# A change to a kernel

A Trainium2 kernel in Tile for eight cores. Each change is traced through the code before it is run; then its result is given, and at the end why.

## The inputs

From the reference program:

~~~python
D_MODEL = 1024
BATCH = 1
SEQ = 512
DEPTH = 2
N_MIXERS = 4
EXPAND = 2
D_INNER = EXPAND * D_MODEL
NORM_EPS = 1e-6
ROPE_THETA = 10000.0
Q_BLOCK = 128
A_HEADS = 16
A_HEAD_DIM = D_INNER // A_HEADS
A_IDX_HEADS = 16
A_IDX_DIM = 64
A_TOPK_MAX = 256
A_SPLITS = (A_HEADS * A_HEAD_DIM, A_HEAD_DIM, A_HEAD_DIM, A_IDX_HEADS * A_IDX_DIM, A_IDX_DIM, A_IDX_HEADS, D_INNER)
B_HEADS = 16
B_HEAD_DIM = D_INNER // B_HEADS
B_CONFIGS = ((128, 1), (512, 4), (2048, 16))
C_HEADS = 8
C_QK_DIM = D_MODEL // C_HEADS
C_V_DIM = D_INNER // C_HEADS
C_CHUNK = 128
C_SPLITS = (C_HEADS * C_QK_DIM, C_HEADS * C_QK_DIM, D_INNER, D_INNER)
D_HEADS = 16
D_K_DIM = D_INNER // D_HEADS
D_V_DIM = D_INNER // D_HEADS
D_CHUNK = 64
kernel_name = "hybrid_dsa_dilated_retnet_hgrn2_trunk"
_drawn_inputs = setup_float32
def setup_float32(seed: int = 0) -> dict:
    key = jax.random.key(0)
    ks = jax.random.split(key, 13)
    a_cols = sum(A_SPLITS)
    c_cols = sum(C_SPLITS)
    na, nb_, nc, nd = (_n_layers_of(m) for m in range(N_MIXERS))
    def w(k, shape, fan_in):
        return jax.random.normal(k, shape, jnp.float32) * (fan_in ** -0.5)
    return {
        "x": jax.random.normal(ks[0], (BATCH, SEQ, D_MODEL), jnp.float32),
        "norm_g": 1.0 + 0.02 * jax.random.normal(ks[1], (DEPTH, D_MODEL), jnp.float32),
        "final_g": 1.0 + 0.02 * jax.random.normal(ks[2], (D_MODEL,), jnp.float32),
        "a_w_in": w(ks[3], (na, D_MODEL, a_cols), D_MODEL),
        "a_w_out": w(ks[4], (na, D_INNER, D_MODEL), D_INNER),
        "b_w_in": w(ks[5], (nb_, D_MODEL, 4 * D_INNER), D_MODEL),
        "b_w_out": w(ks[6], (nb_, D_INNER, D_MODEL), D_INNER),
        "c_w_in": w(ks[7], (nc, D_MODEL, c_cols), D_MODEL),
        "c_w_out": w(ks[8], (nc, D_INNER, D_MODEL), D_INNER),
        "d_w_in": w(ks[9], (nd, D_MODEL, 4 * D_INNER), D_MODEL),
        "d_w_out": w(ks[10], (nd, D_INNER, D_MODEL), D_INNER),
        "hgrn_lb_logits": 0.5 * jax.random.normal(ks[11], (DEPTH, D_INNER), jnp.float32),
    }
def setup_float32(seed=0):
    import zlib
    import numpy as np
    out = dict(_drawn_inputs(seed))
    spreads = {}
    factors = {'norm_g': 4.63, 'final_g': 2.786}
    for name, (base, spread) in spreads.items():
        noise = np.random.default_rng([zlib.crc32(name.encode()), seed]).standard_normal(out[name].shape)
        drawn = base * np.exp(spread * noise) if base else spread * noise
        out[name] = __import__('jax').numpy.asarray(drawn.astype(out[name].dtype))
    for name, factor in factors.items():
        out[name] = (out[name] * factor).astype(out[name].dtype)
    return out
def setup_inputs():
    return {k: jnp.asarray(v).astype(jnp.bfloat16) for k, v in setup_float32(0).items()}
~~~

## The kernel

This version passes the check below. Parts that the changes do not touch are left out, as marked.

~~~python
import numpy as np
import ml_dtypes
import concourse.bass as bass
from concourse import mybir
from concourse.libnrt import ArmIdentity
from concourse.kernels.custom_comms.operand import get_peer_info
F32 = mybir.dt.float32
F16 = mybir.dt.float16
BF = mybir.dt.bfloat16
ALU = mybir.AluOpType
ACT = mybir.ActivationFunctionType
AX = mybir.AxisListType
G = [list(range(8))]
ET = mybir.EngineType
ENG = {ET.PE, ET.Activation, ET.DVE, ET.Pool}
NR = 5
WS = 1024.0
def input_shard_spec():
    return {}
def _tables():
    f = (10000.0 ** (-np.arange(0, 128, 2) / 128.0)).astype(np.float32)
    t = np.arange(512).astype(np.float32)
    ang = (t[:, None] * f[None, :]).astype(np.float32)
    c = np.cos(ang.astype(np.float64)).astype(np.float32)
    s = np.sin(ang.astype(np.float64)).astype(np.float32)
    ci, si = c[:, ::2] / WS, s[:, ::2] / WS
    own = np.zeros((8, 64, 244), np.float32)
    qrot = np.zeros((8, 128, 2, 64), np.float32)
# ... lines 29 to 79 left out
def kernel(tc, ins, outs):
    nc = tc.nc
    V, S, P, T, Q = nc.vector, nc.scalar, nc.gpsimd, nc.tensor, nc.sync
# ... lines 83 to 89 left out
    with tc.sbuf_pool(name="sb", bufs=1) as sb, tc.sbuf_pool(name="wk", bufs=2) as wk, \
            tc.psum_pool(name="ps", bufs=6) as ps, tc.psum_pool(name="pacc", bufs=2) as pacc:
        def bank(shape=(128, 512), dt=F32, name="p"):
            return ps.tile(list(shape), dt, tag="p", name=name)
        def abank(shape=(128, 512), dt=F32, name="o"):
            return pacc.tile(list(shape), dt, tag="o", name=name)
        share = {"fa0": "xin", "fa1": "xin1x", "wikf": "sz1x", "q1": "wq", "q2": "wz", "sz1": "zz", "th": "iqrot", "hgd0": "sqj", "hgd1": "wiqf",
                 "sz": "xT", "Sr": "iqd", "Sl": "xin", "hgF": "iqb", "h2s": "hs", "Sm": "iqa", "Sa": "iqb", "below": "iqb", "r1": "sz1x", "rz": "iqr", "fo": "xo",
                 "cs": "qd", "vT1": "qst", "v1": "zd", "htok": "wq", "h2": "zz", "zh": "iqa", "th1": "sz1x", "poz": "iqr", "qh10": "kall", "pTa": "xin1", "pTb": "wkv",
                 "m0": "wik", "m1": "wikh", "m2": "wikl", "xg": "xoh", "e00": "xoh", "e01": "iqh", "e10": "iql", "e11": "vall",
                 "qh00": "W2", "qh11": "kc", "oz10": "mb", "oz11": "cm",
                 "self_": "wiq", "qsw": "iqr", "iqp": "wiqh", "iqsw": "xin", "qr": "wiql", "oz": "wiq", "b1": "zst"}
        def st(shape, dt, name):
            return sb.tile(list(shape), dt, name=name, tag=share.get(name, name))
        def gate(tile_ap, dep_ap):
            P.tensor_copy(tile_ap, dep_ap)
        idb = st([128, 128], BF, "idb")
# ... lines 107 to 118 left out
        wq = st([128, 8, 256], BF, "wq")
        wz = st([128, 8, 256], BF, "wz")
        S.dma_start_transpose(out=gT[:].unsqueeze(1), in_=ins["norm_g"][:, :].rearrange("l (k p) -> (l k) p", p=128))
        pid = Q.partition_id()
        own_x = x.rearrange("(i c) d -> c i d", c=8)[bass.ds(pid, 1), :, :].rearrange("c i d -> (c i) d")
# ... lines 124 to 140 left out
        wrm = st([128, 512], F16, "wrm")
        def warm(n):
            pw = bank()
            for _ in range(n):
                T.matmul(pw[:], ones16[:], wrm[:], start=True, stop=True)
# ... lines 146 to 154 left out
        wiql = st([128, 8, 128], F16, "wiql")
        wiqf = st([128, 8, 128], F32, "wiqf")
        wikf = st([128, 8, 80], F32, "wikf")
        wikh = st([128, 8, 80], F16, "wikh")
        wikl = st([128, 8, 80], F16, "wikl")
        with tc.manual_schedule(engines=ENG | {ET.SP}):
            P.memset(ones16[:], 1.0)
            P.memset(wrm[:], 0.0)
            P.memset(mhalf[:], -0.5)
            P.memset(onesf[:], 1.0)
            P.memset(onesb[:], 1.0)
            warm(11)
            pxo = bank([128, 8, 64], BF)
            for k in range(8):
                T.transpose(pxo[:, k, :], xo[:, k * 128:(k + 1) * 128], idb[0:64, 0:64])
            warm(3)
            V.tensor_copy(gf[:].rearrange("p l k -> p (l k)"), gT[:])
            V.tensor_scalar(gs[:], gf[:, 0, :], WS, None, ALU.mult)
            hf = (slice(0, 4), slice(4, 8))
            for e in hf:
                for t in range(2):
                    V.tensor_tensor(wiqf[:, e, :].rearrange("p k (t h j) -> p k t h j", t=2, h=2)[:, :, t, :, :],
                                    wiq[:, e, :].rearrange("p k (h t j) -> p k t h j", h=2, t=2)[:, :, t, :, :],
                                    gs[:, e].unsqueeze(2).unsqueeze(3).to_broadcast([128, 4, 2, 32]), ALU.mult)
                S.copy(wiqh[:, e, :], wiqf[:, e, :])
            S.copy(xoT[:], pxo[:])
            S.activation(sq[:], xo[:], ACT.Square, accum_out=ssq[:])
            for e in hf:
                V.tensor_tensor(wiql[:, e, :], wiqf[:, e, :], wiqh[:, e, :], ALU.subtract)
            V.tensor_scalar(ms[:], ssq[:], 1.0 / 1024, 1e-6, ALU.mult, ALU.add)
            P.tensor_copy(idf[:], idb[0:64, 0:64])
            P.tensor_copy(id16[:], idb[:])
            P.tensor_tensor(rst[:], ms[:], mhalf[0:64, :], ALU.pow)
            V.tensor_tensor(wikf[:], wik[:], gs[:].unsqueeze(2).to_broadcast([128, 8, 80]), ALU.mult)
            V.tensor_copy(wikh[:], wikf[:])
            V.tensor_tensor(wikl[:], wikf[:], wikh[:], ALU.subtract)
            P.tensor_tensor(xoh[:], xoT[:], gf[:, 0, :].unsqueeze(2).to_broadcast([128, 8, 64]), ALU.mult)
            iall = st([128, 8, 2, 64], F16, "iall")
            kall = st([128, 8, 64], F16, "kall")
            vall = st([128, 4, 128], F16, "vall")
            iqd = st([128, 2, 8, 64], F16, "iqd")
            ex1 = tc.collective(replica_groups=G, shared_outs=[iall[:], kall[:], vall[:], iqd[:]], sems=4, stream="e1")
            cc = ex1.__enter__()
            ro = st([64, 192], F32, "ro")
            piq = abank()
            for e in hf:
                for j, w_ in enumerate((wiqh, wiql)):
                    for k in range(e.start, e.stop):
                        T.matmul(piq[:], w_[:, k, :], xT[:, k, :], start=(k == 0 and j == 0), stop=(k == 7 and j == 1))
            warm(4)
            pk2 = bank([64, 80])
            n = 0
            for k in range(8):
                for w_ in (wikh, wikl):
                    T.matmul(pk2[:], xoT[:, k, :], w_[:, k, :], start=(n == 0), stop=(n == 15))
                    n += 1
            kst = st([64, 3, 128], F16, "kst")
            P.memset(kst[:, 2, 64:128], 0.0)
            ta = st([128, 512], F32, "iqa")
            tb2 = st([128, 512], F32, "iqb")
            iqsw = st([128, 512], F32, "iqsw")
            c8 = lambda t: t[:].rearrange("p (c i) -> p c i", c=8)
            ci8 = lambda t: t.rearrange("p (i c) -> p c i", c=8)
            S.copy(c8(iqsw)[0:64, :, :], ci8(piq[64:128, :]))
            S.copy(c8(iqsw)[64:128, :, :], ci8(piq[0:64, :]))
            V.tensor_scalar(ro[:], own[:, 0:192], rst[:], None, ALU.mult)
            V.tensor_tensor(c8(ta), ci8(piq[:]), iqrot[:, 0, :].rearrange("p (c i) -> p c i", c=8), ALU.mult)
            P.tensor_tensor(tb2[:], iqsw[:], iqrot[:, 1, :], ALU.mult)
            iwr = st([64, 2, 16], F16, "iwr")
            S.mul(iwr[:, 0, :], pk2[:, 64:80], 1.0 / WS)
            def rope_tok(dst, src, cos, sin, d, nm):
                ta = st([64, 2 * d], F32, nm + "a")
                tb_ = st([64, 2 * d], F32, nm + "b")
                cb = cos.unsqueeze(1).to_broadcast([64, 2, d])
                V.tensor_tensor(ta[:].rearrange("p (t j) -> p t j", t=2), src.rearrange("p (t j) -> p t j", t=2), cb, ALU.mult)
                V.tensor_tensor(tb_[:, 0:d], src[:, d:2 * d], sin, ALU.mult)
                V.tensor_tensor(tb_[:, d:2 * d], src[:, 0:d], sin, ALU.mult)
                V.tensor_tensor(dst[:, 0:d], ta[:, 0:d], tb_[:, 0:d], ALU.subtract)
                V.tensor_tensor(dst[:, d:2 * d], ta[:, d:2 * d], tb_[:, d:2 * d], ALU.add)
            ikr = st([64, 64], F32, "ikr")
            rope_tok(ikr, pk2[:, 0:64], ro[:, 128:160], ro[:, 160:192], 32, "ri")
            V.tensor_copy(kst[:, 1, :].rearrange("p (a j) -> p a j", a=2), ikr[:].unsqueeze(1).to_broadcast([64, 2, 64]))
            V.scalar_tensor_tensor(iwr[:, 1, :], pk2[:, 64:80], 1.0 / WS, iwr[:, 0, :], ALU.mult, ALU.subtract)
            V.tensor_tensor(kst[:, 2, 0:64], ikr[:], kst[:, 1, 0:64], ALU.subtract)
            iqr = st([128, 8, 64], F32, "iqr")
            iqh = st([128, 8, 64], F16, "iqh")
            iql = st([128, 8, 64], F16, "iql")
            V.tensor_tensor(iqh[:], c8(ta), c8(tb2), ALU.add)
            iwm = st([128, 2, 4, 2, 8], F32, "iwm")
            iwp = st([128, 2, 4, 2], F32, "iwp")
            def spread():
                for l in range(2):
                    V.tensor_tensor(iwm[:, l, :, :, :], piw[:, :, 16 * l:16 * l + 16].rearrange("p b (r g) -> p b g r", g=2),
                                    misc[:, 768:776].unsqueeze(1).unsqueeze(1).to_broadcast([128, 4, 2, 8]), ALU.mult)
                V.tensor_reduce(iwp[:], iwm[:], AX.X, ALU.add)
            W2 = st([128, 8, 2, 64], F16, "W2")
            sTb = misc[:, 512:768].rearrange("p (b i) -> p b i", b=4).unsqueeze(2).to_broadcast([128, 4, 2, 64])
            def w2(e):
                P.tensor_tensor(W2[:, :, e, :].rearrange("p (b g) i -> p b g i", b=4), sTb, iwp[:, e, :, :].unsqueeze(3).to_broadcast([128, 4, 2, 64]), ALU.mult)
            warm(4)
            pit = bank([128, 2, 64], F16)
            for a in range(2):
                T.transpose(pit[:, a, :], kst[:, a + 1, :], id16[0:64, 0:64])
            piw = bank([128, 4, 32])
            for b in range(4):
                T.matmul(piw[:, b, :], misc[0:64, b * 128:(b + 1) * 128], iwr[:].rearrange("p l r -> p (l r)"), start=True, stop=True)
            prr = bank([128, 64])
            T.matmul(prr[:], rst[:].to_broadcast([64, 128]), idf[:], start=True, stop=True)
            iT = st([128, 2, 64], F16, "iT")
            S.copy(iT[:], pit[:])
            pk = bank([64, 256])
            for k in range(8):
                T.matmul(pk[:], xoh[:, k, :], wkv[:, k, :], start=(k == 0), stop=(k == 7))
            n0 = cc.remote_dma_broadcast_einops(iall[:], iT[:], remote_sem=cc.sems[3], repeat="R p a i -> S p R a i")
            rrow = st([128, 64], F32, "rrow")
            S.copy(rrow[:], prr[:])
            def do_iql():
                V.tensor_tensor(iqr[:], c8(ta), iqh[:], ALU.subtract)
                V.tensor_tensor(iql[:], iqr[:], c8(tb2), ALU.add)
            tot = 0
            for hl, src in ((0, iqh), (1, iql)):
                if hl:
                    do_iql()
                    spread()
                for t in range(2):
                    tot += cc.remote_dma_broadcast_einops(
                        iqd[hl * 64 + t * 32:hl * 64 + t * 32 + 32, :, :, :], src[t * 64:t * 64 + 64, :, :],
                        remote_sem=cc.sems[2], rearrange="R (h j) S i -> S j h R i", sizes=dict(h=2, j=32))
            gate(wq[0:1, 0, 0:1], iql[0:1, 0, 0:1])
            gate(wz[0:1, 0, 0:1], iql[0:1, 0, 0:1])
            gate(cm[0:1, 0:1], iql[0:1, 0, 0:1])
            Q.dma_start(out=wq[:], in_=aw[:, :, bass.ds(pid * 256, 256)])
            Q.dma_start(out=wz[:], in_=aw[:, :, bass.ds(pid * 256 + 3408, 256)])
            Q.dma_start(out=cm[:], in_=tb["cm"][bass.ds(pid, 1), :, :].rearrange("c i d -> (c i) d"))
            w2(0)
            w2(1)
            cc.wait_inc(cc.sems[3], n0, acquire=[iall[:]])
            cc.wait_inc(cc.sems[2], tot, acquire=[iqd[:]])
            qst = st([128, 2, 8, 64], F16, "qst")
            zst = st([128, 2, 8, 64], F16, "zst")
            qd = st([128, 2, 8, 64], F16, "qd")
            qsw = st([128, 2, 8, 64], F16, "qsw")
            zd = st([128, 8, 2, 64], F16, "zd")
            def proj(w_, dst, h, late=False):
                pq = bank([128, 512])
                for k in range(8):
                    T.matmul(pq[:], wg[:, w_, k, h * 128:(h + 1) * 128], xT[:, k, :], start=(k == 0), stop=(k == 7))
                ev = lambda: S.copy(dst[:, h, :, :], ci8(pq[:]))
                if late:
                    return ev
                ev()
            def a2a(dst, recv, nm):
                with tc.collective(replica_groups=G, shared_outs=[recv[:]], sems=1, stream=nm) as cc:
                    n1 = cc.remote_dma_broadcast_einops(recv[:], dst[:], remote_sem=cc.sems[0], rearrange="R p h S i -> S p R h i")
                    cc.wait_inc(cc.sems[0], n1, acquire=[recv[:]])
            warm(5)
            mb = st([128, 512], BF, "mb")
            P.memset(mb[64:128, :], 0.0)
            def kslot(tile, a, nb, lo=0, hi=128):
                return tile[lo:hi, :, a, :].rearrange("p r (k i) -> p k r i", k=4)[:, 0:nb, :, :]
            iqp = st([128, 2, 4, 8, 16], F16, "iqp")
            for g in range(2):
                V.tensor_copy(iqp[:, g, :, :, :], iqd[:, g, :, :].rearrange("p r (b i) -> p b r i", b=4))
            rope_tok(kst[:, 0, :], pk[:, 0:128], ro[:, 0:64], ro[:, 64:128], 64, "rk")
            vst = st([64, 128], F16, "vst")
            V.tensor_scalar(vst[:], pk[:, 128:256], rst[:], 0.5, ALU.mult, ALU.mult)
            qrs = st([128, 2, 64], F32, "qrs")
            V.scalar_tensor_tensor(qrs[:], qrot[:], 128.0 ** -0.5, rrow[:].unsqueeze(1).to_broadcast([128, 2, 64]), ALU.mult, ALU.mult)
            wo0 = [sb.tile([128, 4, 1024], BF, name="wo0", tag="wo%d" % j) for j in range(4)]
            wl1 = st([128, 8, 4, 256], BF, "wl1")
            rot1 = st([128, 2, 512], F16, "rot1")
            b1 = st([128, 512], F16, "b1")
            gF = st([128, 512], BF, "gF")
            wos = [(j, e) for j in range(4) for e in range(2)]
            def load_wo0(js):
                for j, e in js:
                    Q.dma_start(out=wo0[j][:, e * 2:e * 2 + 2, :], in_=awo[:, j * 4 + e * 2:j * 4 + e * 2 + 2, :])
            xg = st([128, 8, 64], F16, "xg")
            P.tensor_tensor(xg[:], xoT[:], gf[:, 1, :].unsqueeze(2).to_broadcast([128, 8, 64]), ALU.mult)
            idF = st([128, 128], F32, "idF")
            P.tensor_copy(idF[:], idb[:])
            selb = st([128, 4, 2, 128], BF, "selb")
            qr = st([128, 4, 8, 2, 16], F16, "qr")
            selb = st([128, 4, 2, 128], BF, "selb")
            for g in range(2):
                P.tensor_copy(selb[:, :, g, :], misc[:, 0:512].rearrange("p (b q) -> p b q", b=4))
            kc = st([128, 4, 128], F16, "kc")
            def kv_path():
                pkt = bank([128, 64], F16)
                T.transpose(pkt[:], kst[:, 0, :], id16[0:64, 0:64])
                kT = st([128, 64], F16, "kT")
                S.copy(kT[:], pkt[:])
                n1 = cc.remote_dma_broadcast_einops(kall[:], kT[:], remote_sem=cc.sems[0], repeat="R p i -> S p R i")
                n2 = cc.remote_dma_broadcast_einops(vall[:], vst[:], remote_sem=cc.sems[1], repeat="R (k i) f -> S (R i) k f", sizes=dict(k=4, i=16))
                P.tensor_tensor(wg[:, 0, 4:8, :], wq[:, 4:8, :], gf[:, 0, 4:8].unsqueeze(2).to_broadcast([128, 4, 256]), ALU.mult)
                gate(wo0[0][0:1, 0, 0:1], wz[0:1, 0, 0:1])
                load_wo0(wos[:3])
                for k in range(2, 8, 2):
                    P.tensor_tensor(wg[:, 1, k:k + 2, :], wz[:, k:k + 2, :], gf[:, 0, k:k + 2].unsqueeze(2).to_broadcast([128, 2, 256]), ALU.mult)
                cc.wait_inc(cc.sems[0], n1, acquire=[kall[:]])
                cc.wait_inc(cc.sems[1], n2, acquire=[vall[:]])
                ex1.__exit__(None, None, None)
                P.tensor_copy(kc[:].rearrange("p k (r i) -> p k r i", r=8), kall[:].rearrange("p r (k i) -> p k r i", k=4))
            def wq_(ks):
                for k in ks:
                    S.activation(wg[:, 0, k, :], wq[:, k, :], ACT.Copy, scale=gf[:, 0, k:k + 1])
            pscf = abank([128, 512])
            psc = pscf[0:64, :]
            tiles = [(b, g) for b in (3, 2, 1, 0) for g in range(2)]
            rel = {}
            def score(b, g):
                N = 128 * (b + 1)
                pr = bank([128, 512])
                T.matmul(pr[:, 0:N], iqp[:, g, b, :, :], kslot(iall, 0, b + 1), start=True, stop=False)
                T.matmul(pr[:, 0:N], iqp[:, g, b, :, :], kslot(iall, 1, b + 1), start=False, stop=True)
                rh = wk.tile([128, 512], F16, tag="rh", name="rh", bufs=4)
                S.activation(rh[:, 0:N], pr[:, 0:N], ACT.Relu)
                rl = wk.tile([128, 512], F16, tag="rl", name="rl", bufs=4)
                V.scalar_tensor_tensor(rl[:, 0:N], pr[:, 0:N], 0.0, rh[:, 0:N], ALU.max, ALU.subtract)
                rel[(b, g)] = (rh, rl)
            def ssum(n, b, g):
                N = 128 * (b + 1)
                rh, rl = rel[(b, g)]
                for e, r_ in enumerate((rh, rl)):
                    T.matmul(pscf[:, 0:N], W2[:, 2 * b + g, :, :], r_[:, 0:N], start=(n == 0 and e == 0), stop=(n == 7 and e == 1))
            for n in range(11):
                if n < 8:
                    score(*tiles[n])
                    if n == 1:
                        kv_path()
                    if 3 <= n < 7:
                        wq_((n - 3,))
                if n >= 3:
                    ssum(n - 3, *tiles[n - 3])
            Sl = st([64, 512], F32, "Sl")
            S.copy(Sl[:, 128:512], pscf[64:128, 128:512])
            S.copy(Sl[:, 0:128], pscf[64:128, 0:128])
            late = {}
            for k in range(2):
                S.activation(wg[:, 1, k, :], wz[:, k, :], ACT.Copy, scale=gf[:, 0, k:k + 1])
            proj(0, qst, 0)
            late[0] = proj(0, qst, 1, True)
            late[1] = proj(1, zst, 0, True)
            late[2] = proj(1, zst, 1, True)
            warm(16)
            lo = st([64, 1], F32, "lo")
            Sr = st([64, 512], F32, "Sr")
            V.tensor_tensor_reduce(Sr[:], psc, Sl[:], 1.0, 3e38, ALU.add, ALU.min, lo[:])
            Sa = st([64, 512], F32, "Sa")
            hi = st([64, 1], F32, "hi")
            V.tensor_tensor_reduce(Sa[:], Sr[:], cm[:], 1.0, -3e38, ALU.add, ALU.max, hi[:])
            V.tensor_scalar(hi[:], hi[:], lo[:], 1e-30, ALU.subtract, ALU.max)
            inv = st([64, 1], F32, "inv")
            V.reciprocal(inv[:], hi[:])
            nb = st([64, 1], F32, "nb")
            V.tensor_scalar(nb[:], lo[:], inv[:], -1.0, ALU.mult, ALU.mult)
            Sn = st([64, 512], F16, "Sn")
            S.activation(Sn[:], Sa[:], ACT.Relu, scale=inv[:], bias=nb[:])
            Sm = st([64, 512], F32, "Sm")
            q1 = st([128, 2, 8, 64], F32, "q1")
            q2 = st([128, 2, 8, 64], F32, "q2")
            exq = tc.collective(replica_groups=G, shared_outs=[qd[:], qsw[:]], sems=2, stream="e2q")
            ccq = exq.__enter__()
            def sendq(h):
                pat = "R p S i -> S p R i"
                n = ccq.remote_dma_broadcast_einops(qd[:, h, :, :], qst[:, h, :, :], remote_sem=ccq.sems[h], rearrange=pat)
                for c in (0, 64):
                    n += ccq.remote_dma_broadcast_einops(qsw[c:c + 64, h, :, :], qst[64 - c:128 - c, h, :, :], remote_sem=ccq.sems[h], rearrange=pat)
                return n
            def gotq(h, n):
                ccq.wait_inc(ccq.sems[h], n, acquire=[qd[:, h, :, :], qsw[:, h, :, :]])
            def qro(h, a):
                if a < 2:
                    P.tensor_tensor((q1, q2)[a][:, h, :, :], (qd, qsw)[a][:, h, :, :], qrs[:, a, :].unsqueeze(1).to_broadcast([128, 8, 64]), ALU.mult)
                else:
                    P.tensor_tensor(qr[:, :, :, h, :], q1[:, h, :, :].rearrange("p r (b i) -> p b r i", b=4),
                                    q2[:, h, :, :].rearrange("p r (b i) -> p b r i", b=4), ALU.subtract)
            cnt = st([64, NR + 1, 3], F32, "cnt")
            lev = st([64, NR], F32, "lev")
            thrs = st([64, NR + 1, 3], F32, "thrs")
            td = st([64, NR, 3], F32, "td")
            j3 = st([64, 3], F32, "j3")
            junk = [st([64, 512], F16, "junk%d" % e) for e in range(2)]
            junk2 = st([64, 512], F16, "junk2")
            for r in range(NR):
                t_ = own[:, 241:244] if r == 0 else thrs[:, r, :]
                S.activation(junk2[:], Sn[:], ACT.Sign, bias=t_[:, 2:3], scale=-1.0, accum_out=cnt[:, r, 2:3])
                if r in (0, 2, 3):
                    late[max(r - 1, 0)]()
                if r == 0:
                    nlo = st([64, 1], F32, "nlo")
                    P.tensor_scalar(nlo[:], lo[:], -1.0, None, ALU.mult)
                if r == 4:
                    S.activation(Sm[:], Sa[:], ACT.Identity, bias=nlo[:])
                if r == 0:
                    nq = sendq(0)
                    gotq(0, nq)
                    qro(0, 0)
                    nq = sendq(1)
                    qro(0, 1)
                    qro(0, 2)
                    gotq(1, nq)
                    exq.__exit__(None, None, None)
                if r == 3:
                    qro(1, 0)
                    exz = tc.collective(replica_groups=G, shared_outs=[zd[:]], sems=1, stream="e2z")
                    ccz = exz.__enter__()
                    nz = ccz.remote_dma_broadcast_einops(zd[:], zst[:], remote_sem=ccz.sems[0], rearrange="R p h S i -> S p R h i")
                    gate(wo0[1][0:1, 2, 0:1], zst[0:1, 0, 0, 0:1])
                    qro(1, 1)
                    qro(1, 2)
                    ccz.wait_inc(ccz.sems[0], nz, acquire=[zd[:]])
                    exz.__exit__(None, None, None)
                V.tensor_scalar(junk[0][:], Sn[:], t_[:, 0:1], 0.0, ALU.is_lt, ALU.add, accum_out=cnt[:, r, 0:1])
                if r:
                    V.tensor_tensor(td[:, r, :], t_, own[:, 211 + 3 * r:214 + 3 * r], ALU.add)
                V.tensor_scalar(junk[1][:], Sn[:], t_[:, 1:2], 0.0, ALU.is_lt, ALU.add, accum_out=cnt[:, r, 1:2])
                V.scalar_tensor_tensor(j3[:], cnt[:, r, :], 1.0, own[:, 208:211], ALU.mult, ALU.is_le, accum_out=lev[:, r:r + 1])
                V.scalar_tensor_tensor(thrs[:, r + 1, :], own[:, 226 + 3 * r:229 + 3 * r], lev[:, r:r + 1], td[:, r, :] if r else own[:, 211:214], ALU.mult, ALU.add)
            load_wo0(wos[3:])
            for k in range(0, 8, 2):
                for e in range(2):
                    Q.dma_start(out=wl1[:, k + e, :, :], in_=bw[:, k + e, :, bass.ds(pid * 256, 256)])
            Q.dma_start(out=rot1[:], in_=tb["rot1"][:, :, :])
            Q.dma_start(out=b1[:], in_=tb["b1"][:, :])
            for e in range(2):
                Q.dma_start(out=gF[64 * e:64 * e + 64, :], in_=ins["final_g"][512 * e:512 * e + 512].unsqueeze(0).to_broadcast([64, 512]))
            zz = st([128, 16, 64], F32, "zz")
            P.tensor_tensor(zz[:], zd[:].rearrange("p r h i -> p (r h) i"), rrow[:].unsqueeze(1).to_broadcast([128, 16, 64]), ALU.mult)
            up = st([64, 1], F32, "up")
            V.tensor_scalar(up[:], thrs[:, NR, 0:1], 3.0 * 4.0 ** -(NR + 1), None, ALU.add)
            S.activation(junk2[:], Sn[:], ACT.Sign, bias=up[:], scale=-1.0, accum_out=cnt[:, NR, 0:1])
            below = st([64, 512], F32, "below")
            V.scalar_tensor_tensor(below[:], Sn[:], up[:], Sm[:], ALU.is_lt, ALU.mult)
            m8 = st([64, 8], F32, "m8")
            V.max(m8[:], below[:])
            rk = st([64, 1], F32, "rk")
            V.tensor_scalar(rk[:], cnt[:, NR, 0:1], 272.0, 258.0, ALU.min, ALU.max)
            thr = st([64, 1], F32, "thr")
            j8 = st([64, 8], F32, "j8")
            V.scalar_tensor_tensor(j8[:], own[:, 192:200], rk[:], m8[:], ALU.is_equal, ALU.mult, accum_out=thr[:])
            V.tensor_scalar(mb[0:64, :], Sm[:], thr[:], -1e30, ALU.is_lt, ALU.mult)
            th = st([128, 16, 64], F32, "th")
            sz = st([128, 16, 64], F32, "sz")
            def silu():
                S.activation(th[:], zz[:], ACT.Tanh, scale=0.5)
                for sl in (slice(32, 64), slice(0, 32)):
                    P.tensor_tensor(sz[:, :, sl], zz[:, :, sl], th[:, :, sl], ALU.mult)
                    P.tensor_tensor(sz[:, :, sl], sz[:, :, sl], zz[:, :, sl], ALU.add)
            oz = st([128, 16, 64], F16, "oz")
            pSs, pms, dns, dgs, pes, po0 = {}, {}, {}, {}, {}, {}
            def rows0(b):
                N = 128 * (b + 1)
                for g in range(2):
                    pS = bank([128, 512])
                    T.matmul(pS[:, 0:N], qr[:, b, 4 * g:4 * g + 4, :, :], kc[:, 0:b + 1, :], start=True, stop=False)
                    T.matmul(pS[:, 0:N], selb[:, b, g, :], mb[:, 0:N], start=False, stop=True)
                    pSs[(b, g)] = pS
            def soft0(b, mid=None):
                N = 128 * (b + 1)
                pms[b] = wk.tile([128, 2, 512], F16, tag="pm", name="pm", bufs=3)
                dns[b] = wk.tile([128, 2], F32, tag="dn", name="dn", bufs=4)
                for g in range(2):
                    mx = wk.tile([128, 1], F32, tag="mx0", name="mx0", bufs=8)
                    V.tensor_reduce(mx[:], pSs[(b, g)][:, 0:N], AX.X, ALU.max, negate=True)
                    S.activation(pms[b][:, g, 0:N], pSs[(b, g)][:, 0:N], ACT.Exp, bias=mx[:], accum_out=dns[b][:, g:g + 1])
                if mid:
                    mid()
            def diag0(b):
                rd = wk.tile([128, 2], F32, tag="rd", name="rd", bufs=2)
                V.reciprocal(rd[:], dns[b][:])
                dgs[b] = wk.tile([128, 2, 128], F16, tag="dgr", name="dgr", bufs=2)
                for g in range(2):
                    V.tensor_scalar(dgs[b][:, g, :], id16[:], rd[:, g:g + 1], None, ALU.mult)
            lates = []
            def late0():
                while lates:
                    lates.pop(0)()
            def tr0(b, engs, evs="SV"):
                pe = wk.tile([128, 4, 256], F16, tag="pe", name="pe", bufs=3)
                for n, k0 in enumerate(range(0, b + 1, 2)):
                    nk = min(2, b + 1 - k0)
                    pt = bank([128, 2, 256])
                    for k in range(k0, k0 + nk):
                        for g in range(2):
                            T.matmul(pt[:, k - k0, g * 128:(g + 1) * 128], pms[b][:, g, k * 128:(k + 1) * 128], dgs[b][:, g, :], start=True, stop=True)
                    eng = S.copy if engs[n] == "S" else V.tensor_copy
                    def ev(eng=eng, o=pe[:, k0:k0 + nk, :], i=pt[:, 0:nk, :]):
                        eng(o, i)
                    if engs[n] in evs:
                        ev()
                    else:
                        lates.append(ev)
                pes[b] = pe
            def pv0(b):
                j = b // 2
                if b % 2:
                    po0[j] = abank([128, 2, 256])
                for k in range(b + 1):
                    T.matmul(po0[j][:, b % 2, :], vall[:, k, :], pes[b][:, k, :], start=(k == 0), stop=(k == b))
            def v4(ap):
                return ap.rearrange("p b (h i) -> p b h i", i=16)
            def fin0(j):
                V.tensor_tensor(oz[:, :, 32 * j:32 * j + 32].rearrange("p h (b i) -> p b h i", b=2), v4(po0[j][:]), sz[:, :, 32 * j:32 * j + 32].rearrange("p h (b i) -> p b h i", b=2), ALU.mult)
            for b in (3, 2, 1, 0):
                rows0(b)
            soft0(3)
            silu()
            soft0(2)
            diag0(3)
            soft0(1, mid=lambda: tr0(3, "SV", evs="S"))
            soft0(0)
            diag0(2)
            late0()
            tr0(2, "SV", evs="S")
            diag0(1)
            late0()
            pv0(3)
            tr0(1, "S")
            diag0(0)
            pv0(2)
            fin0(1)
            tr0(0, "S")
            pv0(1)
            pv0(0)
            fin0(0)
            warm(3)
            hT = st([128, 8, 64], F32, "hT")
            hg = [st([128, 2, 64], F16, "hg%d" % p) for p in range(4)]
            hs = st([128, 8, 64], BF, "hs")
            hgd = [st([128, 2, 8, 2, 64], F16, "hgd%d" % a) for a in range(2)]
            r1 = st([128, 8, 64], F16, "r1")
            ex3 = tc.collective(replica_groups=G, shared_outs=[hgd[0][:], hgd[1][:], r1[:]], sems=5, stream="e3")
            cc = ex3.__enter__()
            for p in range(4):
                py = bank([128, 2, 64])
                two = slice(2 * p, 2 * p + 2)
                for k in range(2):
                    d = p * 2 + k
                    for h in range(16):
                        T.matmul(py[:, k, :], wo0[h // 4][:, h % 4, d * 128:(d + 1) * 128], oz[:, h, :], start=(h == 0), stop=(h == 15))
                for k in range(2):
                    d = p * 2 + k
                    V.scalar_tensor_tensor(hg[p][:, k, :], py[:, k, :], gf[:, 1, d:d + 1], xg[:, d, :], ALU.mult, ALU.add)
                V.tensor_tensor(hT[:, two, :], py[:], xoT[:, two, :], ALU.add)
                S.activation(hs[:, two, :], hT[:, two, :], ACT.Square)
                n1 = cc.remote_dma_broadcast_einops(hgd[p // 2][:, p % 2, :, :, :], hg[p][:], remote_sem=cc.sems[p], repeat="R p k i -> S p R k i")
            def hm(k):
                return hgd[k // 4][:, (k // 2) % 2, :, k % 2, :].rearrange("p r (k i) -> p k r i", k=4)
            pqk = {(g, 0): bank() for g in range(2)}
            def r1x(ks, h, g):
                for k in ks:
                    T.matmul(pqk[(g, h)][:], wl1[:, k, g, h * 128:(h + 1) * 128], hm(k), start=(k == 0), stop=(k == 7))
            def got(p):
                cc.wait_inc(cc.sems[p], n1, acquire=[hgd[p // 2][:, p % 2, :, :, :]])
            got(0)
            for g in range(2):
                r1x((0, 1), 0, g)
            pss = bank([64, 1])
            for k in range(8):
                T.matmul(pss[:], hs[:, k, :], onesb[:, 0:1], start=(k == 0), stop=(k == 7))
            m_ = st([64, 1], F32, "n1m")
            V.tensor_scalar(m_[:], pss[:], 1.0 / 1024, 1e-6, ALU.mult, ALU.add)
            r_ = st([64, 1], F32, "n1r")
            P.tensor_tensor(r_[:], m_[:], mhalf[0:64, :], ALU.pow)
            got(1)
            for g in range(2):
                r1x((2, 3), 0, g)
            pr_ = bank([128, 64])
            T.matmul(pr_[:], r_[:].to_broadcast([64, 128]), idf[:], start=True, stop=True)
            r1o = st([128, 64], F16, "n1rr")
            V.tensor_copy(r1o[:], pr_[:])
            n2 = cc.remote_dma_broadcast_einops(r1[:], r1o[:], remote_sem=cc.sems[4], repeat="R p i -> S p R i")
            for p in (2, 3):
                got(p)
                for g in range(2):
                    r1x((2 * p, 2 * p + 1), 0, g)
            cc.wait_inc(cc.sems[4], n2, acquire=[r1[:]])
            ex3.__exit__(None, None, None)
            wo1 = [sb.tile([128, 4, 1024], BF, name="wo1", tag="wo%d" % j) for j in range(4)]
            gate(wo1[0][0:1, 0, 0:1], r1[0:1, 0, 0:1])
            for j in range(4):
                for e in range(2):
                    Q.dma_start(out=wo1[j][:, e * 2:e * 2 + 2, :], in_=bwo[:, j * 4 + e * 2:j * 4 + e * 2 + 2, :])
            r1k = r1[:].rearrange("p r (k i) -> p k r i", k=4)
            cs = st([128, 2, 512], F16, "cs")
            for a in range(2):
                V.tensor_tensor(cs[:, a, :].rearrange("p (k r i) -> p k r i", k=4, r=8), rot1[:, a, :].rearrange("p (k r i) -> p k r i", k=4, r=8), r1k, ALU.mult)
            rz16 = st([128, 512], F16, "rz16")
            P.tensor_copy(rz16[:].rearrange("p (k r i) -> p k r i", k=4, r=8), r1k)
            qkh = {}
            def rope1(g, h, W=V):
                m = [st([128, 512], F16, "m%d" % (2 * g + j)) for j in range(2)]
                o_ = st([128, 512], F16, "qh%d%d" % (g, h))
                e = es[(g, h)]
                W.tensor_tensor(m[0][:], e[:], cs[:, 0, :], ALU.mult)
                W.tensor_tensor(m[1][:], e[:], cs[:, 1, :], ALU.mult)
                V.tensor_tensor(o_[0:64, :], m[0][0:64, :], m[1][64:128, :], ALU.subtract)
                V.tensor_tensor(o_[64:128, :], m[0][64:128, :], m[1][0:64, :], ALU.add)
                qkh[(g, h)] = o_
            es = {}
            def evac(g, h):
                e = st([128, 512], F16, "e%d%d" % (g, h))
                S.activation(e[:], pqk[(g, h)][:], ACT.Copy, scale=(-128.0 ** -0.5 if g == 0 else 1.0))
                es[(g, h)] = e
# ... lines 660 to 671 left out
            def rows1(h):
                for b in (3, 2, 1, 0):
                    N = 128 * (b + 1)
                    if b:
                        pS = bank([128, 512])
                    o = 0 if b else 256
                    T.matmul(pS[:, o:o + N], qkh[(0, h)][:, b * 128:(b + 1) * 128], qkh[(1, h)][:, 0:N], start=True, stop=True)
                    pS1[(h, b)] = pS[:, o:o + N]
            def soft1(h, bs):
                if h not in dn1:
                    dn1[h] = wk.tile([128, 4], F32, tag="dn1", name="dn1")
                for b in bs:
                    N = 128 * (b + 1)
                    mx = wk.tile([128, 1], F32, tag="mx", name="mx", bufs=8)
                    jk = wk.tile([128, 512], F32, tag="pm", name="jk", bufs=3)
                    V.tensor_tensor_reduce(jk[:, 0:N], pS1[(h, b)], b1[:, (3 - b) * 128:512], 1.0, 3e38, ALU.add, ALU.min, mx[:])
                    pm1[(h, b)] = wk.tile([128, 512], F16, tag=("rh", "rl")[b % 2], name="pm1", bufs=4)
                    S.activation(pm1[(h, b)][:, 0:N], jk[:, 0:N], ACT.Exp, scale=-1.0, bias=mx[:], accum_out=dn1[h][:, b:b + 1])
            def diag1(h, bs):
                lo_, n = min(bs), len(bs)
                rd = wk.tile([128, 4], F32, tag="rd1", name="rd1", bufs=4)
                V.reciprocal(rd[:, 0:n], dn1[h][:, lo_:lo_ + n])
                for b in bs:
                    dg1[(h, b)] = wk.tile([128, 128], F16, tag="dgr1", name="dgr1", bufs=8)
                    V.tensor_scalar(dg1[(h, b)][:], id16[:], rd[:, b - lo_:b - lo_ + 1], None, ALU.mult)
            pt1 = {}
            def trm(h):
                for b in (3, 2, 1, 0):
                    if b:
                        pt = bank([128, 4, 128])
                    o = 0 if b else 2
                    pt1[(h, b)] = pt[:, o:o + b + 1, :]
                    for k in range(b + 1):
                        T.matmul(pt[:, o + k, :], pm1[(h, b)][:, k * 128:(k + 1) * 128], dg1[(h, b)][:], start=True, stop=True)
            def tre(h, eng):
                for b in (3, 2, 1, 0):
                    (S.copy if eng[3 - b] == "S" else V.tensor_copy)(pT1[h][:, 0:b + 1, b * 128:(b + 1) * 128], pt1[(h, b)])
            pvs = {}
            def vproj(h, ks):
                if h not in pvs:
                    pvs[h] = abank([128, 512])
                for k in ks:
                    T.matmul(pvs[h][:], wl1[:, k, 2, h * 128:(h + 1) * 128], hm(k), start=(k == 0), stop=(k == 7))
                if ks[-1] == 7:
                    V.tensor_tensor(vT1[:, h, :], pvs[h][:], rz16[:], ALU.mult)
            def vtr(h):
                pv = bank([128, 4, 128], F16)
                for k2 in range(4):
                    T.transpose(pv[:, k2, :], vT1[:, h, k2 * 128:(k2 + 1) * 128], id16[:])
                S.mul(v1[:, :, h * 128:h * 128 + 128], pv[:], 0.5)
            zp = {}
            def zmm(h):
                zp[h] = bank([128, 512])
                for k in range(8):
                    T.matmul(zp[h][:], wl1[:, k, 3, h * 128:(h + 1) * 128], hm(k), start=(k == 0), stop=(k == 7))
            def zsilu(h):
                z1 = wk.tile([128, 512], F32, tag="pe", name="z1", bufs=3)
                V.tensor_tensor(z1[:], zp[h][:], rz16[:], ALU.mult)
                t1 = wk.tile([128, 512], F32, tag="t1", name="t1")
                S.activation(t1[:], z1[:], ACT.Tanh, scale=0.5)
                P.tensor_tensor(t1[:], t1[:], z1[:], ALU.mult)
                P.tensor_tensor(sz1[:, h, :], t1[:], z1[:], ALU.add)
# ... lines 734 to 737 left out
            def zhalf(a):
                pz = bank([128, 256])
                pzh.append(pz)
                for k in range(8):
                    T.matmul(pz[:], wl1[:, k, 3, 128:256], hm(k)[:, 2 * a:2 * a + 2, :, :], start=(k == 0), stop=(k == 7))
            def zf1(a):
                sl = slice(a * 256, a * 256 + 256)
                V.tensor_tensor(zh[:, sl], pzh[a][:], rz16[:, sl], ALU.mult)
                S.activation(th1[:, sl], zh[:, sl], ACT.Tanh, scale=0.5)
            def zf2(a):
                sl = slice(a * 256, a * 256 + 256)
                if a == 0:
                    V.tensor_tensor(oz1[1][:, :, 0:32].rearrange("p c (k i) -> p k c i", k=2), po1[1][:, sl].rearrange("p (k c i) -> p k c i", k=2, c=8),
                                    poz[:, sl].rearrange("p (k c i) -> p k c i", k=2, c=8), ALU.mult)
                    return
                V.tensor_tensor(poz[:, sl], po1[1][:, sl], zh[:, sl], ALU.mult)
                for k in range(2 * a, 2 * a + 2):
                    sk = slice(k * 128, k * 128 + 128)
                    V.scalar_tensor_tensor(oz1[1][:, :, 16 * k:16 * k + 16], th1[:, sk].rearrange("p (c i) -> p c i", c=8),
                                           1.0, poz[:, sk].rearrange("p (c i) -> p c i", c=8), ALU.add, ALU.mult)
            def send1(h):
                return cc4.remote_dma_broadcast_einops(od[h][:], oz1[h][:], remote_sem=cc4.sems[h], rearrange="R p S i -> S p R i")
            def pv1(h, bs):
                if h not in po1:
                    po1[h] = abank()
                for b in bs:
                    for k in range(b + 1):
                        T.matmul(po1[h][:, b * 128:(b + 1) * 128], v1[:, k, h * 128:(h + 1) * 128], pT1[h][:, k, b * 128:(b + 1) * 128], start=(k == 0), stop=(k == b))
            def fin1(h):
                V.tensor_tensor(oz1[h][:].rearrange("p c (k i) -> p k c i", k=4), po1[h][:].rearrange("p (k c i) -> p k c i", k=4, c=8),
                                sz1[:, h, :].rearrange("p (k c i) -> p k c i", k=4, c=8), ALU.mult)
                return send1(h)
# ... lines 770 to 773 left out
            def wout1(h, a):
                py = bank([128, 2, 2, 64])
                for k in range(2):
                    for e in range(2):
                        d = e * 4 + 2 * a + k
                        for r in range(8):
                            T.matmul(py[:, k, e, :], wo1[r // 2][:, 2 * (r % 2) + h, d * 128:(d + 1) * 128], od[h][:, r, :], start=(r == 0), stop=(r == 7))
                V.tensor_tensor((hv if h == 0 else h2)[:, 2 * a:2 * a + 2, :, :], py[:], hv[:, 2 * a:2 * a + 2, :, :], ALU.add)
# ... lines 782 to 829 left out
            def trn(a):
                for k in range(2 * a, 2 * a + 2):
                    T.transpose(pth[a][:, (k - 2 * a) * 128:(k - 2 * a + 1) * 128], h2[:, k, :, :].rearrange("p h i -> p (h i)"), idF[:])
            def ssum(a):
                for k in range(2 * a, 2 * a + 2):
                    for e in range(2):
                        for o in range(2):
                            T.matmul(ps2[64 * o:64 * o + 64, :], h2s[:, k, e, :], onesb[:, 0:1], start=(k == 0 and e == 0), stop=(k == 3 and e == 1))
            def sq2(a):
                S.activation(h2s[:, 2 * a:2 * a + 2, :, :], h2[:, 2 * a:2 * a + 2, :, :], ACT.Square)
            def gmul(a):
                V.tensor_tensor(hgF[:, a * 256:a * 256 + 256], pth[a][:], gF[:, a * 256:a * 256 + 256], ALU.mult)
# ... lines 842 to 881 left out
~~~

## The check

Each version is built for the chip and then run in the instruction-level simulator with its race detector on. The run must end, and the outputs must be finite and agree with the reference within bounds. A version can fail by a data race, a semaphore race, a deadlock, NaN or inf, wrong values, a read of memory that it has not written, or a refusal by the build. The simulator fills memory that was never written with NaN and refuses most reads of bytes that still belong to an earlier tile. Tile gives a tile its slot at its first write; tiles of one tag take their slots in the order in which the code first writes them, while other ready work may be reordered; a deadlock over slots is found when the kernel is built. The race detector takes semaphore waits and drains, with what follows from them, as order. Queue order serves between TensorE's matmuls and transposes, except in the row-tile case below; on another engine it does not order a compute instruction's write after an earlier compute instruction's read, whatever the distance. It also counts as data races, when nothing orders them, two engines on one PSUM bank and 32-partition quadrant, reads included; two matmuls from different row tiles of one tiling mode into one bank and quadrant; and two Pool instructions in which different Q7 cores both read or both write the same 16 partitions, the cores being counted from each operand's start partition. A wait on an engine's compute instruction covers its earlier compute instructions. Most reads of SBUF or PSUM bytes last written under another tensor's name are refused, padding included.

## Change 1, to the kernel above

~~~diff
--- before.py
+++ after.py
@@ -233,13 +233,13 @@
                 V.tensor_tensor(dst[:, d:2 * d], ta[:, d:2 * d], tb_[:, d:2 * d], ALU.add)
             ikr = st([64, 64], F32, "ikr")
             rope_tok(ikr, pk2[:, 0:64], ro[:, 128:160], ro[:, 160:192], 32, "ri")
-            V.tensor_copy(kst[:, 1, :].rearrange("p (a j) -> p a j", a=2), ikr[:].unsqueeze(1).to_broadcast([64, 2, 64]))
-            V.scalar_tensor_tensor(iwr[:, 1, :], pk2[:, 64:80], 1.0 / WS, iwr[:, 0, :], ALU.mult, ALU.subtract)
-            V.tensor_tensor(kst[:, 2, 0:64], ikr[:], kst[:, 1, 0:64], ALU.subtract)
             iqr = st([128, 8, 64], F32, "iqr")
             iqh = st([128, 8, 64], F16, "iqh")
             iql = st([128, 8, 64], F16, "iql")
             V.tensor_tensor(iqh[:], c8(ta), c8(tb2), ALU.add)
+            V.tensor_copy(kst[:, 1, :].rearrange("p (a j) -> p a j", a=2), ikr[:].unsqueeze(1).to_broadcast([64, 2, 64]))
+            V.scalar_tensor_tensor(iwr[:, 1, :], pk2[:, 64:80], 1.0 / WS, iwr[:, 0, :], ALU.mult, ALU.subtract)
+            V.tensor_tensor(kst[:, 2, 0:64], ikr[:], kst[:, 1, 0:64], ALU.subtract)
             iwm = st([128, 2, 4, 2, 8], F32, "iwm")
             iwp = st([128, 2, 4, 2], F32, "iwp")
             def spread():
@@ -346,9 +346,9 @@
                 S.copy(kT[:], pkt[:])
                 n1 = cc.remote_dma_broadcast_einops(kall[:], kT[:], remote_sem=cc.sems[0], repeat="R p i -> S p R i")
                 n2 = cc.remote_dma_broadcast_einops(vall[:], vst[:], remote_sem=cc.sems[1], repeat="R (k i) f -> S (R i) k f", sizes=dict(k=4, i=16))
+                gate(wo0[0][0:1, 0, 0:1], wz[0:1, 0, 0:1])
+                load_wo0(wos[:2])
                 P.tensor_tensor(wg[:, 0, 4:8, :], wq[:, 4:8, :], gf[:, 0, 4:8].unsqueeze(2).to_broadcast([128, 4, 256]), ALU.mult)
-                gate(wo0[0][0:1, 0, 0:1], wz[0:1, 0, 0:1])
-                load_wo0(wos[:3])
                 for k in range(2, 8, 2):
                     P.tensor_tensor(wg[:, 1, k:k + 2, :], wz[:, k:k + 2, :], gf[:, 0, k:k + 2].unsqueeze(2).to_broadcast([128, 2, 256]), ALU.mult)
                 cc.wait_inc(cc.sems[0], n1, acquire=[kall[:]])
@@ -396,7 +396,7 @@
             late[0] = proj(0, qst, 1, True)
             late[1] = proj(1, zst, 0, True)
             late[2] = proj(1, zst, 1, True)
-            warm(16)
+            warm(20)
             lo = st([64, 1], F32, "lo")
             Sr = st([64, 512], F32, "Sr")
             V.tensor_tensor_reduce(Sr[:], psc, Sl[:], 1.0, 3e38, ALU.add, ALU.min, lo[:])
@@ -451,6 +451,8 @@
                     gotq(0, nq)
                     qro(0, 0)
                     nq = sendq(1)
+                    gate(wo0[1][0:1, 0, 0:1], qst[0:1, 1, 0, 0:1])
+                    load_wo0(wos[2:4])
                     qro(0, 1)
                     qro(0, 2)
                     gotq(1, nq)
@@ -460,7 +462,7 @@
                     exz = tc.collective(replica_groups=G, shared_outs=[zd[:]], sems=1, stream="e2z")
                     ccz = exz.__enter__()
                     nz = ccz.remote_dma_broadcast_einops(zd[:], zst[:], remote_sem=ccz.sems[0], rearrange="R p h S i -> S p R h i")
-                    gate(wo0[1][0:1, 2, 0:1], zst[0:1, 0, 0, 0:1])
+                    gate(wo0[2][0:1, 0, 0:1], zst[0:1, 0, 0, 0:1])
                     qro(1, 1)
                     qro(1, 2)
                     ccz.wait_inc(ccz.sems[0], nz, acquire=[zd[:]])
@@ -471,7 +473,7 @@
                 V.tensor_scalar(junk[1][:], Sn[:], t_[:, 1:2], 0.0, ALU.is_lt, ALU.add, accum_out=cnt[:, r, 1:2])
                 V.scalar_tensor_tensor(j3[:], cnt[:, r, :], 1.0, own[:, 208:211], ALU.mult, ALU.is_le, accum_out=lev[:, r:r + 1])
                 V.scalar_tensor_tensor(thrs[:, r + 1, :], own[:, 226 + 3 * r:229 + 3 * r], lev[:, r:r + 1], td[:, r, :] if r else own[:, 211:214], ALU.mult, ALU.add)
-            load_wo0(wos[3:])
+            load_wo0(wos[4:])
             for k in range(0, 8, 2):
                 for e in range(2):
                     Q.dma_start(out=wl1[:, k + e, :, :], in_=bw[:, k + e, :, bass.ds(pid * 256, 256)])
@@ -556,10 +558,10 @@
                 return ap.rearrange("p b (h i) -> p b h i", i=16)
             def fin0(j):
                 V.tensor_tensor(oz[:, :, 32 * j:32 * j + 32].rearrange("p h (b i) -> p b h i", b=2), v4(po0[j][:]), sz[:, :, 32 * j:32 * j + 32].rearrange("p h (b i) -> p b h i", b=2), ALU.mult)
+            silu()
             for b in (3, 2, 1, 0):
                 rows0(b)
             soft0(3)
-            silu()
             soft0(2)
             diag0(3)
             soft0(1, mid=lambda: tr0(3, "SV", evs="S"))
~~~

### Trace

1. The diff, hunk by hunk.
 - Hunk 1: the `iqh` add moves ahead of three V instructions that write `kst[:, 1, :]`, `iwr[:, 1, :]`, `kst[:, 2, 0:64]`; the three `st` calls for `iqr`, `iqh`, `iql` move with it.
 - Hunk 2: in `kv_path` the gate on `wo0[0]` and the load, cut to `wos[:2]`, precede the Pool multiply into `wg[:, 0, 4:8, :]`.
 - Hunk 3: `warm(16)` becomes `warm(20)`.
 - Hunk 4: at r == 0, after `sendq(1)`, a gate writes `wo0[1][0:1, 0, 0:1]` from `qst[0:1, 1, 0, 0:1]`, then `load_wo0(wos[2:4])`.
 - Hunk 5: the r == 3 gate targets `wo0[2][0:1, 0, 0:1]` instead of `wo0[1][0:1, 2, 0:1]`.
 - Hunk 6: the final load takes `wos[4:]`.
 - Hunk 7: `silu()` moves ahead of the `rows0` loop.

2. Hunk 1, data. Does the moved add read anything later? It reads `ta` and `tb2`, written by `V.tensor_tensor(c8(ta), ...)` and `P.tensor_tensor(tb2[:], ...)` above. The three passed instructions read `ikr`, `pk2`, `iwr[:, 0, :]`, `kst`; none touches `iqh`. All sit on V, and their consumers (`pit`, `piw`, the sends) come later in the code.

3. Hunk 1, slots. `iqr`, `iqh`, `iql` have tags of their own name; in `share`, `e01` has "iqh", `e10` "iql", `rz` and others "iqr", all later where a tile takes the name. First-write order within each tag is unchanged. V waits for Pool's `tb2` earlier; Pool's `tb2` needs `iqsw` from S and not the passed V work, so no cycle forms.

4. Loads counted. `wos` is (0,0),(0,1),(1,0),(1,1),(2,0),... Previously `[:3]` then `[3:]`; now `[:2]`, `[2:4]`, `[4:]`. The union is all 8 once each: `wo0[0]` in `kv_path`, `wo0[1]` at r == 0, `wo0[2]` and `wo0[3]` after the loop. No half of 4 x 1024 is missed.

5. Hunk 2. Does the gate precede `wz` data? `gate(wo0[0][0:1, 0, 0:1], wz[0:1, 0, 0:1])` reads `wz` loaded by `Q.dma_start(out=wz[:], ...)`; Tile inserts the wait. Pool waits for `wz` before the `wq` multiply, whose DMA is issued earlier; nothing that produces `wz` depends on that multiply. The gate-then-DMA write overlap on `wo0[0]` is an ordinary WAW dependency that Tile semaphores.

6. Hunk 4, operand. The gate is a Pool copy of one F16 element in SBUF into BF in SBUF: legal. Who writes `qst[:, 1]`? `late[0] = proj(0, qst, 1, True)` returns an `ev`, called by `late[max(r - 1, 0)]()` at r == 0, which stands before `sendq(1)` in the same iteration. So `qst[0:1, 1, 0, 0:1]` is written beforehand under that name.

7. Does the gate against the remote send race? Both only read `qst`; the send reads by DMA, the gate by Pool. The next owner of tag "qst" is `vT1`, written by V in layer 1, and it waits on all accessors of `qst`.

8. Deadlock at r == 0? Pool does `sendq(1)`, gate, `qro(0,1)`, `qro(0,2)`, then `gotq(1, nq)`. The gate needs only the S evacuation, which `sendq(1)` already needs. The Q DMAs wait for the gate and do not block Pool. The slots of tags "wo1", "wo0" hold no earlier tile before `wo0`; the local list `wo1` follows later.

9. Hunk 5. `wo0[2]` is first written by this gate at r == 3, `wo0[1]` at r == 0; tags are separate. Then `load_wo0(wos[4:])` overwrites the gate byte of `wo0[2]`. `wo0[3]` has no gate, as its DMA alone writes it. The byte left from `qst` in `wo0[1][0:1,0,0:1]` is replaced by (1,0), covering index 0 of the second axis.

10. Hunk 3. `warm(20)` writes one `bank()`, with start=True each time, from `ones16` and `wrm`. The count adds only four TensorE matmuls on the same bank; release follows the last one.

11. Hunk 7, reads. `silu()` reads `zz` (Pool, written after the loop) and writes `th`, `sz`. `th` has tag "iqrot", `sz` "xT". Are older readers of `xT` finished in code? `proj` calls on `xT` all come before; `late` only evacuates. The `iqrot` readers are at the rope. Both tiles' releases do not depend on `rows0`.

12. Hunk 7, queue cycle. S now runs Tanh ahead of `soft0(3)`'s Exp. Tanh needs `zz`, which needs `zd`, `rrow`, both done without `rows0`. Pool's `sz` pair needs `th`. `rows0` needs `mb` from V, `qr` and `kc` from Pool, all issued earlier. `rows0` takes 8 banks of tag "p" with 6 slots: b = 3, 2, 1 take six, and b = 0 waits for `soft0(3)` to release two.

13. Could that slot wait block `silu`? `silu` takes no PSUM and has no TensorE work, so the first two `rows0` releases come from V reduce and S Exp after Tanh. V's order is unchanged; TensorE's next work, `tr0(3)`, follows `rows0(0)` as before. Tanh does not wait on TensorE.

14. Values: `oz` is formed by `fin0` from `sz`, still later. Lines 29-79 and others left out hold tables only and setup; no changed line relies on them beyond existing names.

15. Weighing: no race, no count change, no slot cycle and no unwritten read follows. The riskiest new access is the gate reading `qst[0:1, 1, 0, 0:1]`, closed by `late[max(r - 1, 0)]()` at r == 0 ahead of it. The forecast is a pass.

Verdict before the run: it passes the check (chance of passing: 88 in 100).

### Result

The version passed the check.

## Why change 1 passed

A near version read memory that it had not written, or went out of bounds:

~~~text
concourse.bass_interp.WorkerFailure: Worker process crashed during simulation: 1 (exit code 1), 2 (exit code 1), 3 (exit code 1), 4 (exit code 1), 5 (exit code 1), 6 (exit code 1), 7 (exit code 1), 8 (exit code 1)
Worker 1 raised RuntimeError: Attempt to read data for sbuf tensor iwr_265 (id: 51) accessed memory that's partially uninitialized
(The other workers' errors are in this exception's `raised`, and on stderr.)
~~~

From that version to this one:

~~~diff
--- before.py
+++ after.py
@@ -238,4 +238,7 @@
             iql = st([128, 8, 64], F16, "iql")
             V.tensor_tensor(iqh[:], c8(ta), c8(tb2), ALU.add)
+            V.tensor_copy(kst[:, 1, :].rearrange("p (a j) -> p a j", a=2), ikr[:].unsqueeze(1).to_broadcast([64, 2, 64]))
+            V.scalar_tensor_tensor(iwr[:, 1, :], pk2[:, 64:80], 1.0 / WS, iwr[:, 0, :], ALU.mult, ALU.subtract)
+            V.tensor_tensor(kst[:, 2, 0:64], ikr[:], kst[:, 1, 0:64], ALU.subtract)
             iwm = st([128, 2, 4, 2, 8], F32, "iwm")
             iwp = st([128, 2, 4, 2], F32, "iwp")
@@ -266,7 +269,4 @@
             rrow = st([128, 64], F32, "rrow")
             S.copy(rrow[:], prr[:])
-            V.tensor_copy(kst[:, 1, :].rearrange("p (a j) -> p a j", a=2), ikr[:].unsqueeze(1).to_broadcast([64, 2, 64]))
-            V.scalar_tensor_tensor(iwr[:, 1, :], pk2[:, 64:80], 1.0 / WS, iwr[:, 0, :], ALU.mult, ALU.subtract)
-            V.tensor_tensor(kst[:, 2, 0:64], ikr[:], kst[:, 1, 0:64], ALU.subtract)
             def do_iql():
                 V.tensor_tensor(iqr[:], c8(ta), iqh[:], ALU.subtract)
~~~

The place that could most easily have broken is the first hunk. It moves the writes of `iwr[:, 1, :]`, `kst[:, 1, :]` and `kst[:, 2, 0:64]` later, past the `iqh` add. Their readers follow in the code: `T.transpose(pit[:, a, :], kst[:, a + 1, :], ...)` and the `piw` matmul on `iwr[:].rearrange("p l r -> p (l r)")`, which reads both halves. In this version the three V lines still stand above those readers, so Tile sees write before read and makes TensorE wait.

The near version has the same lines after `S.copy(rrow[:], prr[:])`, below both readers. There the `piw` matmul read `iwr` with only `iwr[:, 0, :]` written, by `S.mul`. The message says so: `iwr_265` "partially uninitialized". By the code, the `pit` transposes likewise stand above the write of `kst[:, 1, :]` that they read, which the printed message does not report. The deciding rule is from the code and message: Tile draws a dependency from the order in which the code issues accesses, so a write issued after a read cannot feed it.

The other risk, the gate on `qst[0:1, 1, 0, 0:1]`, is closed by `late[max(r - 1, 0)]()` at r == 0, before `sendq(1)`.

On a chip. No chip run of this version is shown, and a pass in the simulator leaves that open.

The trace in hindsight. The forecast was right, and step 2 decided the place the near version broke: "their consumers (`pit`, `piw`, the sends) come later in the code". Step 6 decided the new gate.

Step 3 says "`rz` and others "iqr", all later"; no tile in this kernel takes the name `rz`, but `qsw` and `poz` do share that tag and are later, so nothing turns on it.

Step 8 is false in listing `gotq(1, nq)` among what Pool does: `wait_inc` by default executes nothing and holds no engine, and this core's later accesses of the acquired parts of `qd` and `qsw` wait for the count. Nothing turns on it, since the gate needs only the evacuation of `qst`.

Step 12 is incomplete in "`rows0` needs `mb` from V, `qr` and `kc` from Pool": `mb[64:128, :]` comes from Pool's memset, and `selb` from Pool is read too; nothing turns on it. Its 8 banks against 6 slots recount correctly.

Step 14 guesses that lines left out "hold tables only and setup"; later gaps hold layer code. The pass settles the doubt about slot cycles in this build.

To carry over. When a producer is moved down among instructions of one engine, find the first reader on every other engine and check that each part of the tile it reads is still written above it in the code.
